# A change to a kernel

A Trainium2 kernel in Tile. Each change is traced through the code before it is run; then its result is given, and at the end why.

## The inputs

From the reference program:

~~~python
D_MODEL = 1024
BATCH = 1
SEQ = 256
DEPTH = 2
N_A = DEPTH // 2
N_B = DEPTH - N_A
D_FF = 2816
LRU_WIDTH = D_MODEL
LRU_BLOCKS = 4
LRU_BW = LRU_WIDTH // LRU_BLOCKS
CONV_W = 4
LRU_C = 8.0
N_HEADS = 16
HEAD_DIM = 64
D_ATTN = N_HEADS * HEAD_DIM
Q_BLOCK = 128
EPS = 1e-6
GRID_W = 64
CTX_LEN = 256
FOUR_GROUPS = 4
FOUR_GC = D_MODEL // 8
FOUR_WIDTH = FOUR_GROUPS * FOUR_GC
NA_HEADS = 8
NA_HEAD_DIM = D_MODEL // 16
NA_WIDTH = NA_HEADS * NA_HEAD_DIM
NA_WIN_ROWS = 8
NA_WIN_COLS = 16
POOL_SIZES = (2, 4, 8, 16)
POOL_GC = D_MODEL // len(POOL_SIZES)
MLP_HIDDEN = 4 * D_MODEL
N_MOD = 6
RMS_EPS = 1e-6
N_EVEN = (DEPTH + 1) // 2
N_ODD = DEPTH // 2
_drawn_inputs = setup_inputs
def setup_inputs(seed=0):
    out = dict(first_inputs(seed))
    for name, value in second_inputs(seed + 1).items():
        if name != "x":
            out[name + "_2"] = value
    return out
def setup_inputs(seed=0):
    import zlib
    import numpy as np
    out = dict(_drawn_inputs(seed))
    spreads = {}
    factors = {'ffn1_norm': 8.0,
     'mix_norm': 4.568,
     'a_b_r': 8.0,
     'a_b_i': 8.0,
     'kv_norm': 5.112,
     'k_norm': 8.0,
     'q_norm': 8.0,
     'ffn2_norm': 8.0,
     'norm1_g_2': 7.466,
     'norm2_g_2': 14.7,
     'q_norm_g_2': 24.853,
     'k_norm_g_2': 8.0,
     'rpb_2': 64.0,
     'pool_scale_2': 28.168}
    for name, (base, spread) in spreads.items():
        noise = np.random.default_rng([zlib.crc32(name.encode()), seed]).standard_normal(out[name].shape)
        drawn = base * np.exp(spread * noise) if base else spread * noise
        out[name] = __import__('jax').numpy.asarray(drawn.astype(out[name].dtype))
    for name, factor in factors.items():
        out[name] = (out[name] * factor).astype(out[name].dtype)
    return out
~~~

## The kernel

This version passes the check below. Parts that the changes do not touch are left out, as marked.

~~~python
from contextlib import ExitStack
import numpy as np
import concourse.bass as bass
import concourse.tile as tile
from concourse import mybir
F32 = mybir.dt.float32
F32R = mybir.dt.float32r
AF = mybir.ActivationFunctionType
ALU = mybir.AluOpType
AX = mybir.AxisListType
P = 128
S = 256
D = 1024
DFF = 2816
HID = 4096
EPS = 1e-6
BIG = 1e30
FLUSH_AT = 4
FLUSH_T = 6
TAIL = 1
AHEAD = 600
ACT, ACC = 32, 1
LS, LN = (2, 4), (3, 6)
PIN_E, PIN_M = -1, -2
PIECE = 1024
TAGS, BUFS = {k: 't' for k in ('sq', 'n', 'mn', 'mv', 'q', 'gs', 'mr', 'on', 'y', 'rp', 's', 'p', 'pT','st','sg','wT')}, {'t': 6}
STEPS = ((2, 1), (3, 1))
TICKS = (0, 3)
ODD = 3
WARM, SETUP = 15, 2
EVEN_LOAD, EVEN_PART, EVEN_F = (6, 8, 10, 12), (14, 15, 16, 17), (0, 2, 5, 6, 7, 8)
STICK_LOAD, STICK_PART, STICK_Q = (9, 13), (15, 16, 16, 16), (None, 3)
PIN1 = lambda s, l: s.gains[2]
STICK_N = ((0, 0), (5, 5))
def _chunks(n):
    out = []
    c = 0
    while c < n:
        w = min(512, n - c)
        out.append((c, w))
        c += w
    return out
def _groups(rows, w):
    kt, per = rows // P, 2048 // w
    return [(k, min(per, kt - k)) for k in range(0, kt, per)]
def _pack_tile(w, k0, nk, c0, wd):
    return w[k0 * P : (k0 + nk) * P, c0 : c0 + wd].reshape(nk, P, wd).transpose(1, 0, 2).reshape(P, nk * wd)
def _plan(rows, cols):
    off, plan = 0, []
    for c0, wd in _chunks(cols):
        parts = []
        for k0, nk in _groups(rows, wd):
            parts.append((k0, nk, off))
            off += P * nk * wd
        plan.append((c0, wd, parts))
    return plan, off
def _pack(w):
    plan, total = _plan(*w.shape)
    out = np.empty(total, w.dtype)
    for c0, wd, parts in plan:
        for k0, nk, off in parts:
            out[off : off + P * nk * wd] = _pack_tile(w, k0, nk, c0, wd).reshape(-1)
    return out
def _col(v):
    return np.asarray(v).reshape(-1, P).T
def _turned(x):
    return np.ascontiguousarray(x.T.reshape(4, 2, P, S).transpose(0, 2, 1, 3).reshape(4 * P, 2 * S))
_WEIGHTS = {}
for _l in range(2):
    _WEIGHTS[f"f1a{_l}"] = ("ffn1_w13", _l, D, 2 * DFF)
    _WEIGHTS[f"f1b{_l}"] = ("ffn1_w2", _l, DFF, D)
    _WEIGHTS[f"f2a{_l}"] = ("ffn2_w13", _l, D, 2 * DFF)
    _WEIGHTS[f"f2b{_l}"] = ("ffn2_w2", _l, DFF, D)
    _WEIGHTS[f"m1{_l}"] = ("w_mlp1_2", _l, D, HID)
    _WEIGHTS[f"m2{_l}"] = ("w_mlp2_2", _l, HID, D)
_WEIGHTS["win"] = ("a_w_in", 0, D, 2 * D)
_WEIGHTS["wout"] = ("a_w_out", 0, D, D)
_WEIGHTS["kv"] = ("w_kv", None, D, 2 * D)
_WEIGHTS["wq"] = ("b_w_q", 0, D, D)
_WEIGHTS["wo"] = ("b_w_o", 0, D, D)
_WEIGHTS["wie"] = ("w_in_even_2", 0, D, 2 * D)
_WEIGHTS["woe"] = ("w_out_even_2", 0, D, D)
_VECS = {}
def _vec_table():
    names = []
    for l in range(2):
        names += [(f"ffn1_norm{l}", 8), (f"mix_norm{l}", 8), (f"ffn2_norm{l}", 8), (f"norm1{l}", 8), (f"norm2{l}", 8)]
        names += [(f"b_mod{l}", 48)]
    names += [("kv_norm", 8), ("conv_w", 32), ("conv_b", 8), ("b_r", 8), ("b_i", 8), ("lam", 8)]
    names += [("pool_scale", 8), ("k_norm", 1), ("q_norm", 1), ("k_norm2", 1), ("q_norm2", 1)]
    off = 0
    for n, w in names:
        _VECS[n] = (off, w)
        off += w
    return off
_NV = _vec_table()
def _layout(inputs):
    g = {k: np.asarray(v) for k, v in inputs.items()}
    a = {}
    a["x"] = _turned(g["x"][0])
    a["ctx"] = _turned(g["ctx_2"][0])
    for name, (src, l, _, _) in _WEIGHTS.items():
        w = g[src] if l is None else g[src][l]
        a[name] = np.concatenate([_pack(w[:, :DFF]), _pack(w[:, DFF:])]) if w.shape[1] == 2 * DFF else _pack(w)
    for l in range(2):
        a[f"mod{l}"] = np.ascontiguousarray(g["w_mod_2"][l].T.reshape(24, 2, P, D).transpose(0, 2, 1, 3)).reshape(-1)
    a["c"] = np.concatenate([g["c_2"][0], g["c_ctx_2"]])
    vec = np.zeros((P, _NV), np.float32)
    def put(name, cols):
        o, w = _VECS[name]
        vec[:, o : o + w] = cols
    for l in range(2):
        put(f"ffn1_norm{l}", _col(g["ffn1_norm"][l]))
        put(f"mix_norm{l}", _col(g["mix_norm"][l]))
        put(f"ffn2_norm{l}", _col(g["ffn2_norm"][l]))
        put(f"norm1{l}", _col(g["norm1_g_2"][l]))
        put(f"norm2{l}", _col(g["norm2_g_2"][l]))
        put(f"b_mod{l}", _col(g["b_mod_2"][l]))
    put("kv_norm", _col(g["kv_norm"]))
    put("conv_w", np.concatenate([_col(g["a_conv_w"][0][k]) for k in range(4)], axis=1))
    put("conv_b", _col(g["a_conv_b"][0]))
    put("b_r", _col(g["a_b_r"][0]))
    put("b_i", _col(g["a_b_i"][0]))
    put("lam", _col(g["a_lambda"][0]))
    put("pool_scale", _col(g["pool_scale_2"][0]))
    for name, src in (("k_norm", "k_norm"), ("q_norm", "q_norm"), ("k_norm2", "k_norm_g_2"), ("q_norm2", "q_norm_g_2")):
        v = g[src].reshape(-1)
        put(name, np.concatenate([v, v]).reshape(P, 1))
    a["vec"] = vec
    for name, src in (("wr", "a_w_r"), ("wi", "a_w_i")):
        a[name] = np.ascontiguousarray(g[src][0].reshape(4, 2, P, 256).transpose(2, 0, 1, 3).reshape(P, 2048))
    a["wpool"] = np.ascontiguousarray(g["w_pool_2"][0].reshape(4, 2, P, 256).transpose(2, 0, 1, 3).reshape(P, 2048))
    rpb = g["rpb_2"][0]
    q = np.arange(64)
    start = np.clip(q - 8, 0, 48)
    k = np.arange(64)
    inside = (k[None, :] >= start[:, None]) & (k[None, :] < start[:, None] + 16)
    dc = np.clip(k[None, :] - q[:, None] + 15, 0, 30)
    bias = np.empty((2, 64, 8, 6, 64), np.float32)
    for rp in range(2):
        for s in range(6):
            bias[rp, :, :, s, :] = np.where(inside[:, None, :], rpb[:, 5 + s - rp, :][:, dc].transpose(1, 0, 2), -BIG)
    bias = bias.reshape(P, 2, 4, 384)
    a["rpb"] = np.concatenate([bias[:, :, :2], np.zeros((P, 2, 1, 384), np.float32), bias[:, :, 2:]], axis=2).reshape(P, 2 * 5 * 384)
    i = np.arange(P)
    ident = np.eye(P, dtype=np.float32)
    flip = ident[::-1]
    hidden = np.where(i[:, None] + i[None, :] <= 127, -BIG, 0.0)
    n = np.arange(S)
    ang = 2.0 * np.pi * (np.outer(n, n) % S) / S
    fn = np.concatenate([np.cos(ang), np.sin(ang)], axis=1) / np.sqrt(S * P)
    fn = fn.reshape(2, P, 2 * S).transpose(1, 0, 2).reshape(P, 4 * S)
    angc = 2.0 * np.pi * (np.outer(i, i) % P) / P
    fc = np.concatenate([np.cos(angc), -np.sin(angc)], axis=1)
    pool = np.zeros((4, S, S))
    for gi, w in enumerate((2, 4, 8, 16)):
        lo, hi = np.clip(n - w // 2, 0, S), np.clip(n + w - w // 2, 0, S)
        for t in range(S):
            pool[gi, lo[t] : hi[t], t] = 1.0 / (hi[t] - lo[t])
            pool[gi, t, t] -= 1.0
    pool = pool.reshape(4, 2, P, S).transpose(2, 0, 1, 3).reshape(P, 8 * S)
    a["con"] = np.concatenate([ident, flip, hidden], axis=1).astype(np.float32)
    a["dft"] = np.concatenate([fn.astype(np.float32), g["w_four_2"][0].transpose(1, 0, 2).reshape(P, 512), fc.astype(np.float32)], axis=1)
    a["pool"] = pool.astype(np.float32)
    return a
def v2(t):
    return t.rearrange("p (b n) -> p b n", b=2)
class _Kernel:
    def __init__(self, ctx, tc, dram, out, stop=None):
        self.tc, self.nc, self.dram, self.out, self.stop = tc, tc.nc, dram, out, stop
        pool = lambda name, bufs, **k: ctx.enter_context(tc.tile_pool(name=name, bufs=bufs, **k))
        self.const = pool("const", 1)
        self.raw_p = pool("raw", 4)
        self.hi_p = pool("hi", 4)
        self.lo_p = pool("lo", 4)
        self.act_p = pool("act", ACT)
        self.acc_p = pool("acc", ACC)
        self.junk_p = pool("junk", 1)
        self.sm_p = pool("sm", 6)
        self.ps = pool("ps", 6, space=bass.MemoryType.PSUM)
        self.pt = pool("pt", 2, space=bass.MemoryType.PSUM)
        self.background = []
        self.deferred = []
        self.marks = []
        self.steps = []
        self.early = {}
        self.gains = {}
    def vec(self, name, k=0, n=None):
        o, w = _VECS[name]
        return self.vecs[:, o + k : o + (w if n is None else k + n)]
    def slot(self, name, dtype=F32, shape=(P, 512)):
        tag = TAGS.get(name, "a")
        return self.act_p.tile(list(shape), dtype, tag=tag, name=name, bufs=BUFS.get(tag, ACT))
    def pair(self):
        return self.slot("ah", F32R), self.slot("al", F32R)
    def behind(self, ins):
        return self.tc.issue_after(ins.ins)
    def ahead(self):
        return self.tc.high_priority(AHEAD)
    def next_chunk(self, name, i):
        return self.chunk(name, i, self.marks[-2:-1])
    def bank(self, name="mm"):
        return self.ps.tile([P, 512], F32, tag="mm", name=name)
    def tbank(self, name="tr"):
        return self.pt.tile([P, 512], F32, tag="tr", name=name)
    def split(self, src, hi, lo, engine=None):
        nc = self.nc
        nc.scalar.activation(out=hi, in_=src, func=AF.Copy)
        (engine or nc.vector).tensor_tensor(out=lo, in0=src, in1=hi.bitcast(F32), op=ALU.subtract)
    def raw_tile(self):
        return self.raw_p.tile([P, 2048], F32, tag="raw", name="raw")
    def raw(self, name, off, n):
        if (name, off) in self.early:
            return self.early.pop((name, off))
        t = self.raw_tile()
        self.nc.sync.dma_start(t[:, :n], self.dram[name][off : off + P * n].rearrange("(p n) -> p n", p=P))
        return t
    def wsplit(self, t, n, small):
        hi = self.hi_p.tile([P, 2048], F32R, tag="hi", name="hi")
        lo = self.lo_p.tile([P, 2048], F32R, tag="lo", name="lo")
        piece = 512 if small else PIECE
        for i in range(0, n, piece):
            sl = slice(i, min(n, i + piece))
            self.split(t[:, sl], hi[:, sl], lo[:, sl])
        return hi, lo
    def parts(self, name, parts, wd, pins=(), rider=None):
        out = []
        for k0, nk, off in parts:
# ... lines 229 to 234 left out
            for j in range(nk):
                sl = slice(j * wd, (j + 1) * wd)
                out.append((k0 + j, hi[:, sl], lo[:, sl]))
                if rider is not None:
                    rider(k0 + j, raw[:, sl])
        return out
    def chunk(self, name, i, pins=(), rider=None):
        _, rows, cols = _WEIGHTS[name][1:]
        plan, _ = _plan(rows, cols)
        _, wd, parts = plan[i]
        return wd, self.parts(name, parts, wd, pins, rider)
    def shifted_chunk(self, name, i, sh):
        acc = self.acc_p.tile([P, 512], F32, tag="acc", name="acc")
        def rider(k, w):
            with self.ahead():
                self.scaled_sum(acc, w, sh[:, k : k + 1], k == 0)
        return self.chunk(name, i, rider=rider), acc
    def scaled_sum(self, acc, w, s, first):
        if first:
            self.nc.vector.tensor_scalar(out=acc, in0=w, scalar1=s, scalar2=None, op0=ALU.mult)
        else:
            self.nc.vector.scalar_tensor_tensor(out=acc, in0=w, scalar=s, in1=acc, op0=ALU.mult, op1=ALU.add)
    def chunk_ff(self, name, part, c, pins=()):
        base = part * P * (D // P) * DFF
        c0, wd = _chunks(DFF)[c]
        parts = [(k0, nk, base + P * (D // P) * c0 + P * k0 * wd) for k0, nk in _groups(D, wd)]
        return wd, self.parts(name, parts, wd, pins)
    def mm_token(self, ps, a, t, w, first, last, lo=None):
        nc = self.nc
        k, wh, wl = w
        ah, al = a[k // 2]
        o = (k % 2) * S + t * P
        ah, al = ah[:, o : o + P], al[:, o : o + P]
        if lo != 1:
            nc.tensor.matmul(ps, lhsT=ah, rhs=wh, start=first, stop=False)
            nc.tensor.matmul(ps, lhsT=ah, rhs=wl, start=False, stop=False)
        if lo != 0:
            nc.tensor.matmul(ps, lhsT=al, rhs=wh, start=False, stop=last)
# ... lines 273 to 286 left out
    def defer(self, fn):
        self.deferred.append(fn)
    def flush(self, n=None):
        todo, self.deferred = self.deferred[:n], self.deferred[len(self.deferred[:n]):]
        for fn in todo:
            fn()
    def stages(self, n, *fns, fill=None):
        fill = fill or {}
        for i in range(n + max(lag for _, lag in fns)):
            if i:
                self.flush()
            for fn, lag in reversed(fns):
                if 0 <= i - lag < n:
                    fn(i - lag)
            for fn in fill.get(i, ()):
                fn()
    def unit(self, a, t, chunk, name="mm"):
        wd, ws = chunk
        ps = self.bank(name)
        n = len(self.deferred)
        for i, w in enumerate(ws):
            if i == min(FLUSH_AT, len(ws) - 1):
                self.flush(n)
            self.mm_token(ps[:, :wd], a, t, w, i == 0, i == len(ws) - 1)
        return ps
    def lead_units(self, a, chunk, name="mm"):
        wd, ws = chunk
        ps = [self.bank(name), self.bank(name)]
        with ExitStack() as stack:
            for k2 in range(len(ws) // 2):
                if k2 == 2:
                    self.flush()
                for t in range(2):
                    if (k2, t) in STEPS:
# ... lines 321 to 326 left out
    def turned(self, a, chunk, done, name="mm", lead=False):
        wd, ws = chunk
        nb = wd // S
        if lead:
            banks = [self.bank(name) for _ in range(nb)]
            with ExitStack() as stack:
                for k2 in range(len(ws) // 2):
                    if k2 >= 2:
                        self.flush()
                    for j in range(nb):
                        if (k2, j) in STEPS:
# ... lines 338 to 346 left out
        for j in range(nb):
            ps = self.bank(name)
            for b in range(2):
                n = len(self.deferred)
                for i, w in enumerate(ws):
                    if i == FLUSH_T:
                        self.flush(n)
                    self.mm_turned(ps, a, 2 * j + b, w, i == 0, i == len(ws) - 1)
            done(j, ps)
    def transpose4(self, src, n=4):
        ps = self.tbank()
        for j in range(n):
            self.nc.tensor.transpose(ps[:, j * P : (j + 1) * P], src[:, j * P : (j + 1) * P], self.ident)
        return ps
    def split_tr(self, src, dst, half, t):
        ps = self.transpose4(src)
        for j in range(2):
            if t == 0:
                dst[2 * half + j] = self.pair()
            tr = ps[:, j * S : (j + 1) * S].rearrange("p (b n) -> p b n", b=2)
            hi, lo = (v2(z)[:, :, t * P : (t + 1) * P] for z in dst[2 * half + j])
            self.split(tr, hi, lo)
    def squares(self, k2, src):
        sq = self.slot("sq")
        self.nc.scalar.activation(out=sq, in_=src, func=AF.Square)
        if k2 == 0:
            self.acc_sq = sq
        else:
            self.nc.gpsimd.tensor_tensor(out=self.acc_sq, in0=self.acc_sq, in1=sq, op=ALU.add)
    def fold(self, sq):
        self.nc.gpsimd.tensor_tensor(out=sq[:, 0:S], in0=sq[:, 0:S], in1=sq[:, S : 2 * S], op=ALU.add)
        return sq[:, 0:S]
    def rstd(self, parts, want, tag="rs"):
# ... lines 380 to 386 left out
        ms = self.sm_p.tile([P, 2], F32, tag="ms", name="ms")
        rs = self.sm_p.tile([P, 2], F32, tag=tag, name="rs")
        nc.vector.tensor_scalar(out=ms, in0=ps[:, 0:2], scalar1=1.0 / D, scalar2=EPS, op0=ALU.mult, op1=ALU.add)
        nc.gpsimd.tensor_tensor(out=rs, in0=ms, in1=self.mhalf[:, 0:2], op=ALU.pow)
        if not want:
            return rs, None
        diag = self.slot("diag")
# ... lines 394 to 398 left out
    def spread(self, diag):
        ps = self.tbank()
        self.norm_mm = self.nc.tensor.matmul(ps[:, 0:S], lhsT=self.ones, rhs=diag[:, 0:S], start=True, stop=True)
        return ps[:, 0:S]
    def later_norm(self, parts, want, done, soon=False):
        def one():
            rs, diag = self.rstd(parts, want)
            if not want:
                done(rs, None)
                return
            def two():
                r = self.slot("R")
                ps = self.spread(diag)
                if soon:
                    done(rs, r[:, 0:S], ps)
                    return
                self.nc.scalar.activation(out=r[:, 0:S], in_=ps, func=AF.Copy)
                done(rs, r[:, 0:S])
            (self.steps.append if soon else self.defer)(two)
        (self.steps.append if soon else self.defer)(one)
    def step(self, stack):
        if self.steps:
            self.steps.pop(0)()
            stack.enter_context(self.behind(self.norm_mm))
# ... lines 423 to 435 left out
    def set_norm(self, rs, r):
        self.rs, self.R = rs, r
    def prep(self, gain, k2, xT, want=True):
        xT[k2] = self.gained(self.x[k2], k2, self.vec(gain))
        self.squares(k2, self.x[k2])
        if k2 == 3:
            self.later_norm([self.fold(self.acc_sq)], want, self.set_norm)
    def load(self):
        nc = self.nc
        con = self.const.tile([P, 3 * P], F32, name="con")
        self.x = [self.const.tile([P, 512], F32, name=f"x{k}") for k in range(4)]
        self.vecs = self.const.tile([P, _NV], F32, name="vecs")
        self.ones = self.const.tile([P, P], F32, name="ones")
        nc.gpsimd.memset(self.ones, 1.0)
        self.mhalf = self.const.tile([P, 16], F32, name="mhalf")
        nc.gpsimd.memset(self.mhalf, -0.5)
        warm = self.tbank()
        for _ in range(WARM):
            nc.tensor.matmul(warm[:, 0:P], lhsT=self.ones, rhs=self.ones, start=True, stop=True)
        nc.sync.dma_start(self.vecs, self.dram["vec"])
        first = [self.raw_tile() for _ in range(2)]
        for k in range(4):
            nc.sync.dma_start(self.x[k], self.dram["x"][k * P : (k + 1) * P])
            src = self.dram["f1a0"][(k // 2) * P * 2048 : (k // 2 + 1) * P * 2048].rearrange("(p n) -> p n", p=P)
            for i in range(2):
                sl = slice((k % 2) * 1024 + i * 512, (k % 2) * 1024 + (i + 1) * 512)
                nc.sync.dma_start(first[k // 2][:, sl], src[:, sl])
        for i in range(2):
            self.early["f1a0", i * P * 2048] = first[i]
        self.con = con
        self.ident = con[:, 0:P]
        self.flip = con[:, P : 2 * P]
        self.hidden = con[:, 2 * P : 3 * P]
    def tick(self):
        if self.background:
            self.background.pop(0)()
    def residual(self, k2, ps, scale):
        nc = self.nc
        x = self.x[k2]
        if isinstance(scale, float):
            nc.vector.scalar_tensor_tensor(out=x, in0=ps, scalar=scale, in1=x, op0=ALU.mult, op1=ALU.add)
            return
        for b in range(2):
            sl = slice(b * S, (b + 1) * S)
            nc.vector.scalar_tensor_tensor(
                out=x[:, sl], in0=ps[:, sl], scalar=scale[:, 2 * k2 + b : 2 * k2 + b + 1], in1=x[:, sl], op0=ALU.mult, op1=ALU.add
            )
    def by_token(self, out, ps, op=ALU.mult):
        self.nc.vector.tensor_tensor(out=v2(out), in0=v2(ps), in1=self.R.unsqueeze(1).to_broadcast([P, 2, S]), op=op)
    def ffn(self, a_name, b_name, xT, after, before=None, inject=None, first=False):
# ... lines 486 to 488 left out
        def gate_done(c, j, ps):
            s = s_[j] = self.slot("gs")
            self.by_token(s, ps)
            nc.scalar.activation(out=s, in_=s, func=AF.Silu)
            nc.gpsimd.tensor_tensor(out=v2(s), in0=v2(s), in1=self.R.unsqueeze(1).to_broadcast([P, 2, S]), op=ALU.mult)
        def up_done(c, j, ps):
            s = s_.pop(j)
            nc.vector.tensor_tensor(out=s, in0=ps, in1=s, op=ALU.mult)
            hi, lo = hT[2 * c + j] = self.pair()
            self.split(s, hi, lo)
        for c in range(nch):
# ... lines 500 to 506 left out
            self.turned(xT, gate, lambda j, ps: gate_done(c, j, ps), "g", lead=c == 0)
            if c == 0 and before is not None:
                before()
            up = self.chunk_ff(a_name, 1, c)
            self.turned(xT, up, lambda j, ps: up_done(c, j, ps), "u")
            if (c in TICKS and not first) or (c >= 3 and first):
                self.tick()
            if c == 0 and inject is not None:
                self.flush()
                inject()
        self.gemm2(b_name, hT, 0.5, after)
    def gemm2(self, name, aT, scale, after):
# ... lines 519 to 525 left out
        for h in range(2):
            _, wd, parts = plan[h]
            banks, tiles = [None, None], {}
            for i, j in order:
                n = len(self.deferred)
                if i == 0:
                    banks[j] = self.bank("o")
                if i not in tiles:
                    tiles[i] = self.parts(name, parts[i : i + 1], wd, marks[h : h + 1] if np_ <= 2 else ())
                for b in range(2):
# ... lines 536 to 539 left out
                step += 1
                self.flush(n)
                if i == np_ - 1:
                    self.residual(2 * h + j, banks[j], scale)
                    after(2 * h + j)
    def gemm2_parts(self, name, aT, scale, after):
        _, rows, cols = _WEIGHTS[name][1:]
        plan, _ = _plan(rows, cols)
        tiles = {}
        def load(h, i, pins=()):
            _, wd, parts = plan[h]
            tiles[h, i] = self.parts(name, parts[i : i + 1], wd, pins)
        def part(h, i, j):
            n = len(self.deferred)
            ps = self.bank("o")
            if (h, i) not in tiles:
                load(h, i)
            ws = tiles[h, i]
            for b in range(2):
                for w in ws:
                    self.mm_turned(ps, aT, 2 * j + b, w, w is ws[0], w is ws[-1])
            self.flush(n)
            self.residual(2 * h + j, ps, scale)
            if i == len(plan[h][2]) - 1:
                after(2 * h + j)
        return load, part
    def decay_rate(self):
        nc = self.nc
        t = lambda n: self.const.tile([P, 8], F32, name=n)
# ... lines 569 to 587 left out
    def const_raw(self, name, n, width):
        per = 2048 // width
        out = []
        for i in range(0, n, per):
            m = min(per, n - i)
            t = self.raw_p.tile([P, 2048], F32, tag="raw", name=name)
            self.nc.sync.dma_start(t[:, : m * width], self.dram[name][:, i * width : (i + m) * width])
            out += [t[:, j * width : (j + 1) * width] for j in range(m)]
        return out
    def rglru(self, xT, after):
# ... lines 598 to 615 left out
            self.marks.append(mark)
        for c in range(2):
            self.turned(xT, self.chunk("win", 2 + c), lambda j, ps: rec_done(c, j, ps), lead=c == 0)
        wr, wi = self.const_raw("wr", 4, 512), self.const_raw("wi", 4, 512)
        tt, ii, e0 = [], [], []
        def gate_done(c, j, ps):
            self.by_token(gT[2 * c + j], ps)
        def gates(b):
            tt.append(self.slot("tt")), ii.append(self.slot("ii"))
            for w, bias, dst in ((wr, "b_r", tt[b]), (wi, "b_i", ii[b])):
                ps = self.bank()
                for d in range(2):
                    for c in range(2):
                        nc.tensor.matmul(
                            ps[:, d * S : (d + 1) * S], lhsT=w[b][:, c * 256 + d * P : c * 256 + (d + 1) * P],
                            rhs=xc[b][:, c * S : (c + 1) * S], start=c == 0, stop=c == 1,
                        )
                for d in range(2):
                    self.last = nc.scalar.activation(
                        out=dst[:, d * S : (d + 1) * S], in_=ps[:, d * S : (d + 1) * S], func=AF.Sigmoid, bias=self.vec(bias, 2 * b + d, 1)
                    )
            nc.gpsimd.tensor_tensor(out=ii[b], in0=ii[b], in1=xc[b], op=ALU.mult)
        self.turned(xT, self.chunk("win", 0), lambda j, ps: gate_done(0, j, ps))
        for b in range(4):
            gates(b)
            if b == 0:
                self.decay_rate()
        for b in range(4):
            e0.append(self.slot("e0"))
            for d in range(2):
                f, sl = 2 * b + d, slice(d * S, (d + 1) * S)
                with self.behind(self.last):
                    nc.scalar.activation(out=e0[b][:, sl], in_=tt[b][:, sl], func=AF.Exp, scale=self.rate8[:, f : f + 1])
                    i2 = nc.scalar.activation(out=tt[b][:, sl], in_=tt[b][:, sl], func=AF.Tanh, scale=self.rate4[:, f : f + 1])
            nc.vector.tensor_scalar(out=e0[b], in0=e0[b], scalar1=1.0, scalar2=None, op0=ALU.add)
            p = self.slot("rp")
            nc.vector.scalar_tensor_tensor(out=p, in0=tt[b], scalar=1.0, in1=e0[b], op0=ALU.add, op1=ALU.mult)
            nc.vector.scalar_tensor_tensor(out=e0[b], in0=p, scalar=-4.0, in1=e0[b], op0=ALU.add, op1=ALU.mult)
        with self.behind(i2):
            for b in range(4):
                i3 = nc.scalar.activation(out=tt[b], in_=tt[b], func=AF.Sqrt)
        for b in range(4):
            nc.vector.scalar_tensor_tensor(out=tt[b], in0=e0[b], scalar=-0.5, in1=tt[b], op0=ALU.mult, op1=ALU.mult)
            nc.vector.tensor_scalar(out=e0[b], in0=e0[b], scalar1=-0.5, scalar2=-1.0, op0=ALU.mult, op1=ALU.add)
            nc.gpsimd.tensor_tensor(out=ii[b], in0=ii[b], in1=tt[b], op=ALU.mult)
            for d in range(2):
                sl = slice(d * S, (d + 1) * S)
                nc.vector.tensor_tensor_scan(
                    out=rec[b][:, sl], data0=e0[b][:, sl], data1=ii[b][:, sl], initial=0.0, op0=ALU.mult, op1=ALU.add
                )
        self.turned(xT, self.chunk("win", 1), lambda j, ps: gate_done(1, j, ps))
        aT = [None] * 4
        def gated():
            self.flush()
            with self.behind(i3):
                for b in range(4):
                    nc.scalar.activation(out=gT[b], in_=gT[b], func=AF.Gelu_apprx_tanh)
            for b in range(4):
                y = self.slot("y")
                nc.gpsimd.tensor_tensor(out=y, in0=gT[b], in1=rec[b], op=ALU.mult)
                aT[b] = self.pair()
                self.split(y, *aT[b])
        self.context_gemm(gated)
        self.gemm2("wout", aT, 1.0, after)
    def head_scale(self, ps, rs, r):
        nc = self.nc
        sq = self.slot("sq")
        mark = nc.scalar.activation(out=sq, in_=ps, func=AF.Square, scale=1.0 if rs is None else rs)
        nc.vector.tensor_reduce(out=r, in_=sq.rearrange("p (h d) -> p h d", h=8), axis=AX.X, op=ALU.add)
        nc.gpsimd.tensor_scalar(out=r, in0=r, scalar1=1.0 / 64, scalar2=EPS, op0=ALU.mult, op1=ALU.add)
        nc.gpsimd.tensor_tensor(out=r, in0=r, in1=self.mhalf[:, 0:8], op=ALU.pow)
        if rs is not None:
            nc.gpsimd.tensor_scalar(out=r, in0=r, scalar1=rs, scalar2=None, op0=ALU.mult)
        return mark
    def heads_out(self, n, gain, dst, t):
        def later():
            tr = self.transpose4(n)
            for j in range(2):
                self.nc.scalar.activation(
                    out=dst[j].rearrange("p (c n) -> p c n", c=2)[:, :, t * P : (t + 1) * P],
                    in_=tr[:, j * 256 : (j + 1) * 256].rearrange("p (c n) -> p c n", c=2), func=AF.Copy, scale=gain,
                )
        return later
    def head_norm(self, ps, rs, gain, dst, t, put=None):
        put = put or (lambda i, fn: self.defer(fn))
        r = self.sm_p.tile([P, 8], F32, tag="hr", name="hr")
        mark = self.head_scale(ps, rs, r)
        def later():
            n = self.slot("n")
            self.nc.vector.tensor_tensor(
                out=n.rearrange("p (h d) -> p h d", h=8), in0=ps.rearrange("p (h d) -> p h d", h=8),
                in1=r.unsqueeze(2).to_broadcast([P, 8, 64]), op=ALU.mult,
            )
            put(1, self.heads_out(n, gain, dst, t))
        put(0, later)
        return mark
    def kv_prep(self):
        self.kv_aT = [self.gained(self.x[k2], k2, self.vec("kv_norm"), True) for k2 in range(4)]
        rs = self.rs
        def turn():
            ps = self.tbank()
            self.nc.tensor.matmul(ps[:, 0:2], lhsT=self.flip, rhs=rs, start=True, stop=True)
            self.kv_rs = self.sm_p.tile([P, 2], F32, tag="rsr", name="rsr", bufs=1)
            self.nc.vector.tensor_copy(out=self.kv_rs, in_=ps[:, 0:2])
        self.defer(turn)
    def kv_gemm(self):
        nc = self.nc
        self.kT = [self.slot("kT") for _ in range(4)]
        self.v = [[self.slot("kv") for _ in range(2)] for _ in range(2)]
        for c in range(4):
            ch = self.chunk("kv", c)
            for r in range(2):
                rs = self.kv_rs[:, 1 - r : 2 - r]
                ps = self.unit(self.kv_aT, r, ch)
                if c < 2:
                    self.head_norm(ps, rs, self.vec("k_norm"), self.kT[2 * c : 2 * c + 2], r)
                else:
                    nc.scalar.activation(out=self.v[r][c - 2], in_=ps, func=AF.Copy, scale=rs)
    def stick(self, xT, after):
        nc = self.nc
        qT = [self.slot("qT") for _ in range(4)]
        pin = [None, None]
        fill = {}
        at = lambda step, fn: fill.setdefault(step, []).append(fn)
        def q_done(c, t, ps):
            put = (lambda i, fn: at(STICK_N[t][i], fn)) if c else None
            self.marks.append(self.head_norm(ps, self.rs[:, t : t + 1], self.qgain, qT[2 * c : 2 * c + 2], t, put))
        for t, ps in enumerate(self.lead_units(xT, self.chunk("wq", 0))):
            q_done(0, t, ps)
        wq = self.chunk("wq", 1)
        q_unit = lambda t: q_done(1, t, self.unit(xT, t, wq))
        aT = [None] * 4
        o, p_, wt = {}, {}, {}
        flat = lambda a: a.rearrange("p b n -> p (b n)")
        def scores(h):
            pair, base = h // 2, 64 * (h % 2)
            rows = slice(base, base + 64)
            q = qT[pair // 2][rows, (pair % 2) * S : (pair % 2 + 1) * S]
            k = self.kT[pair // 2][rows, (pair % 2) * S : (pair % 2 + 1) * S]
            z = self.bank("z")
            nc.tensor.matmul(z[:, 0:S], lhsT=self.mask[:, 0:P], rhs=self.mask[:, P : 3 * P], start=True, stop=False, skip_group_check=True)
            nc.tensor.matmul(z[:, 0:P], lhsT=q[:, 0:P], rhs=k[:, P:S], start=False, stop=False, skip_group_check=True)
            nc.tensor.matmul(z[:, P : 3 * P], lhsT=q[:, P:S], rhs=k, start=False, stop=True, skip_group_check=True)
            p, st, sg = self.stay[h % len(self.stay)], self.slot("st", F32, (P, 3, 129)), self.slot("sg", F32, (P, 3, P))
            z3 = z[:, 0:384].rearrange("p (b n) -> p b n", b=3)
            nc.scalar.activation(out=p[:, :, 1:129], in_=z3, func=AF.Sigmoid, scale=-1.0)
            pin[1] = nc.scalar.activation(out=sg, in_=z3, func=AF.Sigmoid)
            pin[0] = nc.vector.tensor_tensor_scan(
                out=flat(st), data0=flat(p), data1=flat(self.fresh), initial=0.0, op0=ALU.mult, op1=ALU.add
            )
            nc.gpsimd.tensor_tensor(out=sg, in0=sg, in1=st[:, :, 0:128], op=ALU.mult)
            p_[h] = flat(sg)
        def turn(h):
            tr = self.transpose4(p_.pop(h), 3)
            wt[h] = self.slot("wT", F32, (P, 384))
            if h % 2:
                nc.scalar.activation(out=wt[h], in_=tr[:, 0:384], func=AF.Copy)
            else:
                nc.vector.tensor_copy(out=wt[h], in_=tr[:, 0:384])
        def weigh(h):
            half, hh = divmod(h, 8)
            if hh == 0:
                o[half] = [self.bank("o"), self.bank("o")]
            wT = wt.pop(h)
            v = [self.v[r][half][:, hh * 64 : (hh + 1) * 64] for r in range(2)]
            od = [o[half][t][:, hh * 64 : (hh + 1) * 64] for t in range(2)]
            nc.tensor.matmul(od[0], lhsT=wT[:, 0:P], rhs=v[1], start=True, stop=True)
            nc.tensor.matmul(od[1], lhsT=wT[:, P : 2 * P], rhs=v[0], start=True, stop=False)
            nc.tensor.matmul(od[1], lhsT=wT[:, 2 * P : 3 * P], rhs=v[1], start=False, stop=True)
            if hh == 7:
                for t in range(2):
                    s = self.slot("on")
                    nc.scalar.activation(out=s, in_=o[half][t], func=AF.Copy)
                    self.defer(lambda t=t, s=s: self.split_tr(s, aT, half, t))
        load, part = self.gemm2_parts("wo", aT, 1.0, after)
        for t, step in enumerate(STICK_Q):
            if step is None:
                q_unit(t)
            else:
                at(step, lambda t=t: q_unit(t))
        self.flush()
        for n in range(2):
            at(STICK_LOAD[n], lambda n=n: load(n, 0, list(pin)))
            for j in range(2):
                at(STICK_PART[2 * n + j], lambda n=n, j=j: part(n, 0, j))
        self.stages(16, (scores, 0), (turn, LS[0]), (weigh, LS[1]), fill=fill)
        self.flush()
        for h in range(2):
            for j in range(2):
                part(h, 1, j)
    def mod_pieces(self, l):
        nc = self.nc
        pieces = []
        def piece(n):
            w = self.raw(f"mod{l}", n * P * 2 * D, 2 * D)
            for s, cols in [(self.silu_c, self.mod[l])] + ([(self.silu_x, self.modx)] if l == 0 and n < 8 else []):
                for b in range(2):
                    junk = self.junk_p.tile([P, D], F32, tag="junk", name="junk")
                    nc.vector.tensor_tensor_reduce(
                        out=junk, in0=w[:, b * D : (b + 1) * D], in1=s, scale=1.0, scalar=0.0, op0=ALU.mult, op1=ALU.add,
                        accum_out=cols[:, 2 * n + b : 2 * n + b + 1],
                    )
        for n in range(24):
            pieces.append(lambda n=n: piece(n))
            if l == 0 and n == 7:
                pieces += [lambda: (self.ctx_gain(), self.context_prep()), self.context_turn]
        pieces.append(lambda: self.mod_done(l))
        return pieces
    def ctx_gain(self):
        self.nc.gpsimd.tensor_tensor(out=self.modx, in0=self.modx, in1=self.vec("b_mod0", 0, 16), op=ALU.add)
        self.nc.gpsimd.tensor_scalar(out=self.Gx, in0=self.modx[:, 8:16], scalar1=1.0, scalar2=None, op0=ALU.add)
        self.nc.gpsimd.tensor_tensor(out=self.Gx, in0=self.Gx, in1=self.vec("norm10"), op=ALU.mult)
    def mod_done(self, l):
        nc = self.nc
        m = self.mod[l]
        nc.gpsimd.tensor_tensor(out=m, in0=m, in1=self.vec(f"b_mod{l}"), op=ALU.add)
        for i in range(2):
            g = self.G[l][i]
            nc.gpsimd.tensor_scalar(out=g, in0=m[:, 24 * i + 8 : 24 * i + 16], scalar1=1.0, scalar2=None, op0=ALU.add)
            nc.gpsimd.tensor_tensor(out=g, in0=g, in1=self.vec(f"norm{i + 1}{l}"), op=ALU.mult)
        if l:
            nc.gpsimd.tensor_tensor(out=m[:, 16:24], in0=m[:, 16:24], in1=self.vec("pool_scale"), op=ALU.mult)
    def modulated(self, n, k2, G, sh):
        nc = self.nc
        hi, lo = self.pair()
        v = self.slot("mv")
        for b in range(2):
            sl, k = slice(b * S, (b + 1) * S), slice(2 * k2 + b, 2 * k2 + b + 1)
            self.last = nc.scalar.activation(out=hi[:, sl], in_=n[:, sl], func=AF.Identity, scale=G[:, k], bias=sh[:, k])
            nc.vector.tensor_scalar(out=v[:, sl], in0=n[:, sl], scalar1=G[:, k], scalar2=sh[:, k], op0=ALU.mult, op1=ALU.add)
        nc.vector.tensor_tensor(out=lo, in0=v, in1=hi.bitcast(F32), op=ALU.subtract)
        return hi, lo
    def scaled(self, r, G, sh):
        nc = self.nc
        hi, lo = self.pair()
        v = self.slot("mv")
        for b in range(2):
            sl, k = slice(b * S, (b + 1) * S), slice(b, b + 1)
            nc.vector.scalar_tensor_tensor(out=v[:, sl], in0=self.x[0][:, sl], scalar=G[:, k], in1=r, op0=ALU.mult, op1=ALU.mult)
            nc.scalar.activation(out=hi[:, sl], in_=v[:, sl], func=AF.Identity, bias=sh[:, k])
        for b in range(2):
            sl, k = slice(b * S, (b + 1) * S), slice(b, b + 1)
            nc.vector.scalar_tensor_tensor(
                out=lo[:, sl], in0=v[:, sl], scalar=sh[:, k], in1=hi[:, sl].bitcast(F32), op0=ALU.add, op1=ALU.subtract
            )
        return hi, lo
    def prep_mod(self, l, which, k2, ops):
        nc = self.nc
        G, sh = self.G[l][which], self.mod[l][:, 24 * which : 24 * which + 8]
        ops[0][k2] = self.gained(self.x[k2], k2, G)
        if k2 < 3:
            self.squares(k2, self.x[k2])
            if k2 == 2:
                self.sq3 = self.fold(self.acc_sq)
            return
        sq = self.slot("sq")
        nc.scalar.activation(out=sq, in_=self.x[3], func=AF.Square)
        def done(rs, r, ps):
            self.set_norm(rs, r)
            ops[1][0] = self.scaled(ps, G, sh)
            nc.scalar.activation(out=r, in_=ps, func=AF.Copy)
            def rest():
                for k in range(1, 4):
                    n = self.slot("mn")
                    nc.gpsimd.tensor_tensor(out=v2(n), in0=v2(self.x[k]), in1=r.unsqueeze(1).to_broadcast([P, 2, S]), op=ALU.mult)
                    ops[1][k] = self.modulated(n, k, G, sh)
                    self.marks.append(self.last)
            if (which, l) == (0, 0):
                self.rest = rest
            else:
                rest()
        self.later_norm([self.sq3, sq[:, 0:S], sq[:, S : 2 * S]], True, done, True)
    def mlp(self, l, ops, after):
        nc = self.nc
        hT = [None] * (HID // S)
        a, b = f"m1{l}", f"m2{l}"
        def done(c, j, ps):
            r = self.slot("mr")
            nc.scalar.activation(out=r, in_=ps, func=AF.Relu)
            nc.vector.tensor_tensor(out=r, in0=ps, in1=r, op=ALU.mult)
            hT[2 * c + j] = self.pair()
            self.split(r, *hT[2 * c + j])
        def first_done(j, ps):
            s, r = self.slot("gs"), self.slot("mr")
            self.by_token(s, ps)
            for b in range(2):
                sl, col = slice(b * S, (b + 1) * S), shw[:, 2 * j + b : 2 * j + b + 1]
                nc.scalar.activation(out=r[:, sl], in_=s[:, sl], func=AF.Relu, bias=col)
                nc.vector.scalar_tensor_tensor(out=r[:, sl], in0=s[:, sl], scalar=col, in1=r[:, sl], op0=ALU.add, op1=ALU.mult)
            hT[j] = self.pair()
            self.split(r, *hT[j])
        ch, acc = self.shifted_chunk(a, 0, self.mod[l][:, 24:32])
        shw = self.sm_p.tile([P, 4], F32, tag="shw", name="shw", bufs=1)
        self.defer(
            lambda: nc.vector.tensor_reduce(
                out=shw, in_=self.transpose4(acc).rearrange("p (b k) -> p b k", b=4), axis=AX.X, op=ALU.add
            )
        )
        self.turned(ops[0], ch, first_done, lead=True)
        for c in range(1, 8):
            ch = self.chunk(a, c, self.marks[PIN_M:][:1] if c == 2 else PIN1(self, l) if c == 1 else ())
            if c >= 2:
                self.tick()
                self.tick()
            self.turned(ops[1], ch, lambda j, ps: done(c, j, ps), lead=c == 1)
        while self.background:
            self.tick()
        self.gemm2(b, hT, self.mod[l][:, 40:48], after)
    def context_prep(self):
        nc = self.nc
        src = [self.slot("ctx") for _ in range(4)]
        for k in range(4):
            nc.sync.dma_start(src[k], self.dram["ctx"][k * P : (k + 1) * P])
            self.squares(k, src[k])
        self.ctx_n = src
        def done(rs, r):
            for n in src:
                nc.gpsimd.tensor_tensor(out=v2(n), in0=v2(n), in1=r.unsqueeze(1).to_broadcast([P, 2, S]), op=ALU.mult)
        self.later_norm([self.fold(self.acc_sq)], True, done)
    def context_turn(self):
        self.ctx_aT = [self.modulated(n, k, self.Gx, self.modx[:, 0:8]) for k, n in enumerate(self.ctx_n)]
    def context_gemm(self, between):
        nc = self.nc
        self.kx = [self.slot("kx") for _ in range(2)]
        self.vx = [self.slot("vx") for _ in range(2)]
        for c in range(2, 4):
            ch = self.chunk("wie", c)
            if c == 3:
                between()
            for t in range(2):
                ps = self.unit(self.ctx_aT, t, ch)
                if c == 2:
                    mark = self.head_norm(ps, None, self.vec("k_norm2"), self.kx, t)
                else:
                    mark = nc.scalar.activation(out=self.vx[t], in_=ps, func=AF.Copy)
            self.marks.append(mark)
    def even(self, ops, after):
        nc = self.nc
        f = [None, None]
        qT = [self.slot("q2") for _ in range(2)]
        kT = [self.slot("k2") for _ in range(2)]
        v = [self.slot("v2") for _ in range(2)]
        def evac(c, t, ps):
            if c == 0:
                nc.scalar.activation(out=f[t], in_=ps, func=AF.Copy)
            elif c == 1:
                self.head_norm(ps, None, self.qgain2, qT, t)
            elif c == 2:
                self.head_norm(ps, None, self.vec("k_norm2"), kT, t)
            else:
                nc.scalar.activation(out=v[t], in_=ps, func=AF.Copy)
        ch, acc = self.shifted_chunk("wie", 1, self.mod[0][:, 0:8])
        shw = self.slot("shw")
        def shift():
            ps = self.tbank()
            nc.tensor.matmul(ps, lhsT=self.ones, rhs=acc, start=True, stop=True)
            nc.scalar.activation(out=shw, in_=ps, func=AF.Copy)
        self.defer(shift)
        qs = []
        for t, ps in enumerate(self.lead_units(ops[0], ch)):
            q = self.slot("q")
            nc.vector.scalar_tensor_tensor(out=q, in0=ps, scalar=self.rs[:, t : t + 1], in1=shw, op0=ALU.mult, op1=ALU.add)
            qs.append(q)
# ... lines 979 to 993 left out
        aT = [None] * 4
        o, l, pp, pt, pin = [None, None], [None, None], {}, {}, [None, None]
        def scores(i):
            t, h = divmod(i, 8)
            if h == 0:
                l[t] = self.sm_p.tile([P, 8], F32, tag=f"l{t}", name="l", bufs=1)
# ... lines 1000 to 1010 left out
            m = self.sm_p.tile([P, 1], F32, tag="m", name="m")
            pin[0] = nc.vector.tensor_tensor_reduce(
                out=p.rearrange("p (b n) -> p b n", b=2), in0=sc.rearrange("p (b n) -> p b n", b=2), in1=bz, scale=-1.0, scalar=BIG,
                op0=ALU.add, op1=ALU.min, accum_out=m,
            )
            pin[1] = nc.scalar.activation(out=p, in_=p, func=AF.Exp, bias=m, scale=-1.0, accum_out=l[t][:, h : h + 1])
            pp[i] = p
        def turn(i):
            tr = self.transpose4(pp.pop(i))
            pt[i] = self.slot("pT")
            nc.scalar.activation(out=pt[i], in_=tr, func=AF.Copy)
# ... lines 1022 to 1040 left out
        def f_unit(t):
            f[t] = self.slot("f")
            evac(0, t, self.unit(xT, t, f_w))
        def four_w():
            for i in range(2):
                ps = self.bank("cw")
                nc.tensor.matmul(ps, lhsT=fc[:, i * P : (i + 1) * P], rhs=wf, start=True, stop=True)
                t = self.slot("cw")
                nc.scalar.activation(out=t, in_=ps, func=AF.Copy)
                cw.append(t)
        def four_n(gr):
# ... lines 1052 to 1059 left out
            def later():
                for i in range(2):
                    nc.tensor.matmul(
                        of[g2][:, gg * S : (gg + 1) * S], lhsT=cw[i][:, gr * P : (gr + 1) * P], rhs=a[:, i * S : (i + 1) * S], start=i == 0, stop=i == 1
                    )
                if gg == 0:
                    return
                aT[g2] = self.pair()
                self.split(of[g2], *aT[g2])
            self.defer(later)
        load, part = self.gemm2_parts("woe", aT, self.mod[0][:, 16:24], after)
        f_unit(0)
        fill = {}
        at = lambda step, fn: fill.setdefault(step, []).append(fn)
        at(EVEN_F[0], lambda: f_unit(1))
        at(EVEN_F[1], four_w)
        for gr in range(4):
            at(EVEN_F[2 + gr], lambda gr=gr: four_n(gr))
        for n in range(4):
            at(EVEN_LOAD[n], lambda n=n: load(n % 2, n // 2, list(pin)))
            at(EVEN_PART[n], lambda n=n: part(n // 2, 0, n % 2))
        self.stages(16, (scores, 0), (turn, LN[0]), (weigh, LN[1]), fill=fill)
        self.flush()
        for h in range(2):
            for j in range(2):
# ... lines 1085 to 1099 left out
    def odd(self, u, after):
# ... lines 1101 to 1105 left out
        for i in range(2):
            acc = self.acc_p.tile([P, 512], F32, tag="acc", name="acc")
# ... lines 1108 to 1145 left out
    def setup(self):
        nc = self.nc
        tl = lambda n, w: self.const.tile([P, w], F32, name=n)
# ... lines 1149 to 1155 left out
        c = self.const.tile([P, 2 * D], F32, name="c")
# ... lines 1157 to 1159 left out
        self.fresh = self.const.tile([P, 3, 129], F32, name="fresh")
# ... lines 1161 to 1163 left out
        for i in range(3):
            p = self.const.tile([P, 3, 129], F32, name=f"stay{i}")
# ... lines 1166 to 1168 left out
        self.mask = self.const.tile([P, 3 * P], F32R, name="mask")
# ... lines 1170 to 1172 left out
    def run(self):
        stop = self.stop
        new = lambda: [None] * 4
        self.load()
        a = new()
        for k in range(4):
# ... lines 1179 to 1188 left out
        for name, phase, gain, want in first:
            b = new() if gain is not None else two()
            if name == stop:
                phase(a, self.emit)
                return
            if gain is not None:
                phase(a, lambda k2: self.prep(gain, k2, b, want))
            else:
# ... lines 1197 to 1212 left out
    def emit(self, k2):
        self.nc.sync.dma_start(self.out[k2 * P : (k2 + 1) * P], self.x[k2])
def _build(arrays, stop=None):
    import concourse.bacc as bacc
    nc = bacc.Bacc("TRN2", target_bir_lowering=False, num_devices=1)
    dram = {n: nc.dram_tensor(f"in_{n}_dram", a.shape, mybir.dt.from_np(a.dtype), kind="ExternalInput").ap() for n, a in arrays.items()}
    out = nc.dram_tensor("out_0_dram", (4 * P, 2 * S), F32, kind="ExternalOutput").ap()
    with tile.TileContext(nc, schedule_with_timeline_sim=True) as tc, ExitStack() as ctx:
        _Kernel(ctx, tc, dram, out, stop).run()
    return nc
def kernel(**inputs):
    from concourse.bass_utils import run_bass_kernel_spmd
    arrays = _layout(inputs)
    nc = _build(arrays)
    r = run_bass_kernel_spmd(nc, [{f"in_{n}_dram": a for n, a in arrays.items()}], core_ids=[0])
    return r.results[0]["out_0_dram"].reshape(4, P, 2, S).transpose(3, 0, 2, 1).reshape(1, S, D)
~~~

## The check

Each version is built for the chip and then run in the instruction-level simulator with its race detector on. The run must end, and the outputs must be finite and agree with the reference within bounds. A version can fail by a data race, a semaphore race, a deadlock, NaN or inf, wrong values, a read of memory that it has not written, or a refusal by the build. The simulator fills memory that was never written with NaN and refuses most reads of bytes that still belong to an earlier tile. Tile gives a tile its slot at its first write; tiles of one tag take their slots in the order in which the code first writes them, while other ready work may be reordered; a deadlock over slots is found when the kernel is built. The race detector takes semaphore waits and drains, with what follows from them, as order. Queue order serves between TensorE's matmuls and transposes, except in the row-tile case below; on another engine it does not order a compute instruction's write after an earlier compute instruction's read, whatever the distance. It also counts as data races, when nothing orders them, two engines on one PSUM bank and 32-partition quadrant, reads included; two matmuls from different row tiles of one tiling mode into one bank and quadrant; and two Pool instructions in which different Q7 cores both read or both write the same 16 partitions, the cores being counted from each operand's start partition. A wait on an engine's compute instruction covers its earlier compute instructions. Most reads of SBUF or PSUM bytes last written under another tensor's name are refused, padding included.

## Change 1, to the kernel above

~~~diff
--- before.py
+++ after.py
@@ -20,7 +20,7 @@
 TAIL = 1
 AHEAD = 600
 ACT, ACC = 32, 1
-LS, LN = (2, 4), (3, 6)
+LS, LN = (3, 6), (3, 6)
 PIN_E, PIN_M = -1, -2
 PIECE = 1024
 TAGS, BUFS = {k: 't' for k in ('sq', 'n', 'mn', 'mv', 'q', 'gs', 'mr', 'on', 'y', 'rp', 's', 'p', 'pT','st','sg','wT')}, {'t': 6}
@@ -29,9 +29,9 @@
 ODD = 3
 WARM, SETUP = 15, 2
 EVEN_LOAD, EVEN_PART, EVEN_F = (6, 8, 10, 12), (14, 15, 16, 17), (0, 2, 5, 6, 7, 8)
-STICK_LOAD, STICK_PART, STICK_Q = (9, 13), (15, 16, 16, 16), (None, 3)
+STICK_LOAD, STICK_PART, STICK_Q = (8, 9, 15, 16), (14, 15, 16, 17), (None, None)
 PIN1 = lambda s, l: s.gains[2]
-STICK_N = ((0, 0), (5, 5))
+STICK_N = ((0, 2), (0, 1))
 def _chunks(n):
     out = []
     c = 0
@@ -793,9 +793,12 @@
                 q_unit(t)
             else:
                 at(step, lambda t=t: q_unit(t))
-        self.flush()
+        while self.deferred:
+            self.flush()
         for n in range(2):
-            at(STICK_LOAD[n], lambda n=n: load(n, 0, list(pin)))
+            for i in range(2):
+                if STICK_LOAD[n + 2 * i] is not None:
+                    at(STICK_LOAD[n + 2 * i], lambda n=n, i=i: load(n, i, list(pin)))
             for j in range(2):
                 at(STICK_PART[2 * n + j], lambda n=n, j=j: part(n, 0, j))
         self.stages(16, (scores, 0), (turn, LS[0]), (weigh, LS[1]), fill=fill)
~~~

### Trace

1. The hunks, in order.
- `LS` goes from (2, 4) to (3, 6): `turn` lags `scores` by 3 and `weigh` by 6. This touches tag `t` (6 slots: `sg`, `st`, `wT`, `on`, `n`, `sq`), PSUM tag `tr` (2 banks) and tag `mm` (6 banks).
- `STICK_LOAD` becomes (8, 9, 15, 16), `STICK_PART` (14, 15, 16, 17), `STICK_Q` (None, None). This touches pools `raw`, `hi`, `lo` (4 slots each), `aT`, `x` and the `mm` banks.
- `STICK_N` becomes ((0, 2), (0, 1)): the steps where the chunk-1 `n` tiles and `qT[2:4]` are written.
- `self.flush()` becomes a loop until `deferred` is empty.
- `load(n, i, list(pin))` is now scheduled for all four `wo` tiles.

2. Indices. `stages` runs `range(16 + 6)`, steps 0 to 21, so every fill step (0, 1, 2, 8, 9, 14 to 17) is reached. `STICK_LOAD[n + 2 * i]` gives (0,0) at 8, (1,0) at 9, (0,1) at 15, (1,1) at 16. For `wo`, `_groups(1024, 512)` yields (0,4) and (4,4), so `parts[i : i + 1]` exists for i = 0 and 1. `weigh(15)` runs at step 21, and the `self.flush()` after `stages` runs its two `split_tr` calls before `part(h, 1, j)`.

3. Is `qT` written before it is read? `q_done(0, t)` defers two `later` calls. `q_unit(0)` flushes them at `i == FLUSH_AT`, and they defer `heads_out`. `q_unit(1)` flushes those, writing `qT[0:2]`. The `while self.deferred` loop drains any remainder and ends, since `heads_out` defers nothing. For chunk 1, both `later` calls sit at step 0; `heads_out` for t=1 lands at step 1 and for t=0 at step 2. `scores(h)` reads `qT[pair // 2]` with `pair = h // 2`, so `qT[2]` is first read at h = 8, six steps after the last write. The tail of `lead_units` is left out and untouched.

4. `mm` banks at the start. Two lead banks are freed by the `later` reads inside `q_unit(0)`. Two q banks stay live to the fill of step 0, next to `z` of head 0. At most five of six are taken. Each q bank is read by the ScalarE Square and later by the VectorE multiply. The Trainium skill, PSUM — Partial Sum Buffer, states that two engines on one bank and quadrant collide even when both only read. Here the multiply takes `in1=r`, which descends from `sq` through `tensor_reduce`, so it follows the Square by data dependence.

5. Is `aT` ready for `part(0, 0, 0)` at step 14? `weigh(7)` runs at step 13 and defers `split_tr(s, aT, 0, t)` twice. Step 14 begins with `if i: self.flush()`, which creates and fills `aT[0]` and `aT[1]`; the fill comes last in the step. Part i=0 covers k = 0 to 3, which is `a[0]` and `a[1]` under the `k // 2` layout of `mm_token`; `mm_turned` itself is left out. Tiles (0,0) and (1,0) were loaded at steps 8 and 9, ahead of their parts at 14, 15 and 16, 17. The `residual` updates of `x[0..3]` keep the order i=0, then i=1.

6. Tag `t`, early steps. First writes run sg0, st0, n, n at step 0. Step 1 holds sg0, two `n`, sg1, st1: five. Step 2 holds sg0, sg1, one `n`, sg2, st2: five. Step 4 holds wT0, wT1, sg2, sg3, sg4, st4: six, exactly full.

7. Tag `t`, step 5 onwards. After `turn(2)` the live tiles are wT0, wT1, wT2, sg3, sg4. `pin[1]` writes sg5, the sixth. The scan into st5 needs a seventh. Is this a slot deadlock? In code order the next release is a step away, so it depends on later work being able to run. The transposes of `turn(3)` read only sg3, which is finished, and need a `tr` bank. The bank of `turn(2)` was freed when wT2 was written, and `turn(3)` is next in `tr` order. Ready work may be reordered, so these transposes run and release sg3, and st5 takes that slot. The Pool multiply `sg * st[:, :, 0:128]` releases st5, and wT3 takes it. `weigh(0)` is a second way out: its `o` banks follow z5 in `mm` order and release wT0. Steps 6 to 12, 14 and 15 repeat the pattern with shifted numbers.

8. Step 13 is the tightest. First writes run on0, on1, wT10, sg13, st13. After `weigh(7)` the live tiles are wT8, wT9, sg10, sg11, sg12.
- on0 takes the sixth slot.
- on1 waits; the `turn(10)` transposes take one `tr` bank and release sg10.
- wT10 waits while holding that bank. The next `tr` user is `split_tr(on0)`; it takes the second bank and its transposes release on0.
- wT10 is written, freeing its bank; `split_tr(on1)` takes it and releases on1 for sg13.
- st13 needs one more: `turn(11)` needs a `tr` bank, which the `split` of on0 frees once its two pairs have tag `a` slots. Both q units have finished by then, so the eight `xT` tiles are no longer read by `stick`. `weigh(8)` also can release wT8, its banks coming right after z13.
Each wait has a release that does not depend on the waiting write. At step 21 only on0 and on1 are new.

9. `mm` banks late. `o[0]` holds two banks from step 6 to 13 and is freed by the `on` copies. From step 14 the order is `o[1]` twice, z14, a part bank, z15, then three part banks. Each part bank is freed by its `residual`, so two fixed banks plus short-lived ones fit in six. The part at step 14 precedes z15 in tag order, and it depends only on `load(0, 0)` and `aT[0:2]`, both from earlier steps.

10. Weight pools and pins. Four `wo` tiles take four `hi` and four `lo` slots; the `wq` tiles were last read before step 0. The head of `parts`, where `pins` is used, is left out. The pins passed are the scan and sigmoid of `scores(8)`, `scores(9)`, `scores(15)` and, at step 16, `scores(15)` again. No `scores` call reads a weight tile, and the tiles pinned at 15 and 16 are first read after step 21, so a pin cannot lie on a cycle through them. In the tail, `(h, i) not in tiles` is now false and no load is repeated. No pool grows, and no semaphore is written by hand.

11. Weighing. No fault follows from the printed lines. Values are unchanged, since the same operations run on the same data with only their positions moved. The riskiest point is tag `t`, which in code order wants seven of six slots from step 5 on and more at step 13. It is closed by `tr = self.transpose4(p_.pop(h), 3)` and the transposes in `split_tr`, which release `sg` and `on` without needing a `t` slot. If anything fails, a slot deadlock at build is the likeliest form. The forecast is a pass.

Verdict before the run: it passes the check (chance of passing: 84 in 100).

### Result

The version passed the check.

## Why change 1 passed

A near version read memory that it had not written, or went out of bounds:

~~~text
RuntimeError: Attempt to read data for sbuf tensor qT_8138 (id: 821) accessed memory that's potentially conflicting with
  - ah_6795 (line 193, 
~~~

From that version to this one:

~~~diff
--- before.py
+++ after.py
@@ -30,7 +30,7 @@
 WARM, SETUP = 15, 2
 EVEN_LOAD, EVEN_PART, EVEN_F = (6, 8, 10, 12), (14, 15, 16, 17), (0, 2, 5, 6, 7, 8)
-STICK_LOAD, STICK_PART, STICK_Q = (5, 10, 14, 15), (15, 15, 16, 17), (0, 0)
+STICK_LOAD, STICK_PART, STICK_Q = (8, 9, 15, 16), (14, 15, 16, 17), (None, None)
 PIN1 = lambda s, l: s.gains[2]
-STICK_N = ((0, 2), (2, 4))
+STICK_N = ((0, 2), (0, 1))
 def _chunks(n):
     out = []
@@ -794,5 +794,6 @@
             else:
                 at(step, lambda t=t: q_unit(t))
-        self.flush()
+        while self.deferred:
+            self.flush()
         for n in range(2):
             for i in range(2):
~~~

The weak point is the first read of `qT[0]`. For chunk 0 the write is deferred twice: `head_norm` defers `later`, and `later` defers `heads_out`, which writes `qT[0:2]`. `stages` does not flush at step 0 (`if i: self.flush()`) and runs `scores(0)` before that step's fill. So two rounds of flushing must come before `stages`. This rule comes from the code; the refusal of a read of bytes under another tile's name comes from the message.

With `STICK_Q` at `(None, None)`, `q_unit(0)` runs both `later` calls at `self.flush(n)` and `q_unit(1)` runs both `heads_out`. `while self.deferred:` then finds nothing left.

The near version had `(0, 0)` and one `self.flush()`. That ran only the two `later` calls, so `scores(0)` was traced before any write of `qT[0]`. This fits the message: `qT_8138` read over bytes of `ah_6795`, both tag `a`. The reader is likely the matmul on `q[:, 0:P]` in `scores(0)`; the message does not name it. The loop alone would likely have closed this too (not run).

The original kernel has the same single flush. There `(None, 3)` put `q_unit(0)` first as round one, and the flush served as round two.

On a chip. No chip run of this version is shown, and a pass in the simulator leaves that open.

The trace in hindsight. One clause of step 9 is wrong: `aT[0:2]` does not come from a step earlier than 14, since the flush that opens step 14 fills it, as step 5 says. It still precedes the part, so the conclusion holds. Step 3 decided it: it counted the two rounds of flushing through `q_unit(0)` and `q_unit(1)`, the place where the near version broke. Step 11 ranked tag `t` as the main risk and left this `qT` read unranked. The result settles the slot doubts of steps 7 and 8: seven wanted of six, and nine at pipeline step 13, built without a deadlock. Step 3 rested on the left-out tail of `lead_units`, step 5 on the left-out `mm_turned`, step 10 on the left-out head of `parts`. The free tag `a` slots in step 8 were a guess, not a count.

To carry over. When a change moves calls that flush a deferred queue, count how many levels deep each write is deferred and check that as many flush rounds come before the first reader, here `scores(0)`, which has no flush ahead of it inside `stages`.
